# A change to a kernel

A Trainium2 kernel in Tile. Each change is traced through the code before it is run; then its result is given, and at the end why.

## The inputs

From the reference program:

~~~python
D_MODEL = 1024
BATCH = 1
SEQ = 512
DEPTH = 2
GRID_W = 64
CTX_LEN = 256
HEAD_DIM = 64
ATTN_DIM = D_MODEL // 2
N_Q_HEADS = ATTN_DIM // HEAD_DIM
N_KV_HEADS = N_Q_HEADS // 4
Q_PER_KV = N_Q_HEADS // N_KV_HEADS
KV_DIM = N_KV_HEADS * HEAD_DIM
GMLP_DIM = D_MODEL - ATTN_DIM
GMLP_GROUP_DIM = 128
N_GMLP_GROUPS = GMLP_DIM // GMLP_GROUP_DIM
CHUNK = 128
MIX_DIM = ATTN_DIM + GMLP_DIM
IN_DIM = ATTN_DIM + 2 * KV_DIM + 2 * GMLP_DIM
FF_DIM = 4 * D_MODEL
Q_BLOCK = 128
ROPE_THETA = 10000.0
EPS = 1e-6
N_MOD = 6
kernel_name = "hybrid_gmlp_gqa_prefix_dit"
_drawn_inputs = setup_inputs
def setup_inputs(seed: int = 0) -> dict:
    key = jax.random.key(seed)
    ks = jax.random.split(key, 17)
    f32 = jnp.float32
    nrm = lambda k, shape, s: (jax.random.normal(k, shape, f32) * s)
    gain = lambda k, shape: 1.0 + 0.02 * jax.random.normal(k, shape, f32)
    return {
        "x": nrm(ks[0], (BATCH, SEQ, D_MODEL), 1.0),
        "c": nrm(ks[1], (BATCH, D_MODEL), 1.0),
        "ctx": nrm(ks[2], (BATCH, CTX_LEN, D_MODEL), 1.0),
        "c_ctx": nrm(ks[3], (D_MODEL,), 1.0),
        "w_mod": nrm(ks[4], (DEPTH, D_MODEL, N_MOD * D_MODEL), D_MODEL ** -0.5),
        "b_mod": nrm(ks[5], (DEPTH, N_MOD * D_MODEL), 0.02),
        "norm1_g": gain(ks[6], (DEPTH, D_MODEL)),
        "w_in": nrm(ks[7], (DEPTH, D_MODEL, IN_DIM), D_MODEL ** -0.5),
        "q_norm_g": gain(ks[8], (DEPTH, HEAD_DIM)),
        "k_norm_g": gain(ks[9], (DEPTH, HEAD_DIM)),
        "gmlp_norm_g": gain(ks[10], (DEPTH, GMLP_DIM)),
        "w_spatial": nrm(ks[11], (DEPTH, N_GMLP_GROUPS, CHUNK, CHUNK), CHUNK ** -0.5),
        "b_spatial": gain(ks[12], (DEPTH, N_GMLP_GROUPS, CHUNK)),
        "w_out": nrm(ks[13], (DEPTH, MIX_DIM, D_MODEL), MIX_DIM ** -0.5),
        "norm2_g": gain(ks[14], (DEPTH, D_MODEL)),
        "w_ff1": nrm(ks[15], (DEPTH, D_MODEL, FF_DIM), D_MODEL ** -0.5),
        "w_ff2": nrm(ks[16], (DEPTH, FF_DIM, D_MODEL), FF_DIM ** -0.5),
    }
def setup_inputs(seed=0):
    import zlib
    import numpy as np
    out = dict(_drawn_inputs(seed))
    spreads = {}
    factors = {'ctx': 3.367,
     'norm1_g': 4.145,
     'q_norm_g': 8.0,
     'k_norm_g': 8.0,
     'gmlp_norm_g': 7.095,
     'b_spatial': 7.271,
     'norm2_g': 2.863}
    for name, (base, spread) in spreads.items():
        noise = np.random.default_rng([zlib.crc32(name.encode()), seed]).standard_normal(out[name].shape)
        drawn = base * np.exp(spread * noise) if base else spread * noise
        out[name] = __import__('jax').numpy.asarray(drawn.astype(out[name].dtype))
    for name, factor in factors.items():
        out[name] = (out[name] * factor).astype(out[name].dtype)
    return out
~~~

## The kernel

This version passes the check below. Parts that the changes do not touch are left out, as marked.

~~~python
from contextlib import ExitStack
import numpy as np
import concourse.bass as bass
import concourse.tile as tile
from concourse import mybir
from concourse._compat import with_exitstack
F32 = mybir.dt.float32
F32R = mybir.dt.float32r
I32 = mybir.dt.int32
AF = mybir.ActivationFunctionType
ALU = mybir.AluOpType
AX = mybir.AxisListType
D = 1024
KT = 8
SEQ = 512
CTX = 256
T = SEQ + CTX
DEPTH = 2
HD = 64
EPS = 1e-6
GELU_A = 0.044715
GELU_S = GELU_A * float(np.sqrt(2.0 / np.pi))
PK1 = {"c": (0, 8), "cc": (8, 16), "bmod": (16, 112), "ng": (112, 144), "gn": (144, 152), "ident": (152, 280)}
PK2 = {"qg": (0, 64), "kg": (64, 128), "bs": (128, 640)}
PAR = {"QK": 4300.0, "TURN": 3000.0, "G": 10500.0, "T": 3200.0, "TC": 2400.0, "PV": 3500.0, "NC": 18000.0, "REL": 1200.0,
       "NP": 0, "P0": 0.0, "P1": 2850.0, "PC": 0.0, "N0": 1800.0, "N1": 2200.0}
MARKS = []
class Flow:
    def __init__(self):
        self.vt = 0.0
        self.todo = []
        self.n = 0
        self.fillers = []
        self.busy = False
    def defer(self, delay, fn):
        self.n += 1
        self.todo.append((self.vt + delay, self.n, fn))
        self.todo.sort(key=lambda e: e[:2])
    def tick(self, ns=0.0):
        self.vt += ns
        if self.busy:
            return
        self.busy = True
        while self.todo and self.todo[0][0] <= self.vt:
            self.todo.pop(0)[2]()
        self.busy = False
    def fill(self, until):
        while self.vt < until:
            if not self.fillers:
                nxt = min([until] + [e[0] for e in self.todo])
                self.vt = max(self.vt, nxt)
            else:
                try:
                    if next(self.fillers[0]) == "wait":
                        nxt = min([until] + [e[0] for e in self.todo])
                        self.vt = max(self.vt, nxt)
                except StopIteration:
                    self.fillers.pop(0)
            self.tick()
    def fill0(self, until):
        while self.vt < until:
            self.vt = max(self.vt, min([until] + [e[0] for e in self.todo]))
            self.tick()
    def step(self):
        while self.fillers:
            try:
                if next(self.fillers[0]) != "wait":
                    break
                return
            except StopIteration:
                self.fillers.pop(0)
        self.tick()
    def drain(self):
        while self.todo:
            self.fill(self.todo[0][0] + 1e-6)
    def run_fillers(self):
        while self.fillers:
            self.fill(self.vt + 1.0)
FILL0 = "oooooooo" + "mmmo" * 8
EARLY = [f"A{i}" for i in range(7, 3, -1)] + [f"B{i}" for i in range(7)] + ["C0", "C1"] + [f"A{i}" for i in range(7, 3, -1)]
DIRECT = {("mod", 0, j, kb) for j in range(4) for kb in (3,)}
PLAN = (("w0", "w1", "kv", "x0", "x1", "A0", "u2", "A1", "A2", "u3", "B0", "B1", "B2"),
        ("u0", "u1", "A0", "kv", "u2", "A1", "u3", "B0", "B1"))
def block_order():
    o = []
    mod = lambda j: [("mod", 0, j, kb) for kb in range(4)]
    tok = lambda l, g: [("tok", l, g, kb) for kb in range(2)]
    for l in range(DEPTH):
        if l == 0:
            o += mod(0) + mod(2) + tok(0, 0)[:1] + mod(1) + mod(3) + tok(0, 0)[1:]
        else:
            o += tok(l, 0)
        for s in PLAN[l]:
            if s[0] in "uw":
                o.append(("u", l, int(s[1])))
            elif s in ("A0", "B0"):
                o += tok(l, 3 if s == "A0" else 4)
        o += tok(l, 1) + tok(l, 2)
        if l == 0:
            o += mod(4) + mod(5)
            rest = mod(6) + mod(7) + mod(8) + mod(9) + mod(10) + mod(11)
            n = 0
            for c in FILL0:
                if c == "m":
                    o.append(rest.pop(0))
                else:
                    if n % 4 == 0:
                        o.append(("out", 0, 0, n // 4))
                    n += 1
            o += rest
        else:
            o += [("out", l, 0, nb) for nb in range(4)]
        o += [("out", l, 1, nb) for nb in range(4)]
        o += [("ff1", l, m) for m in range(4)]
        for ch in range(8):
            if ch < 7:
                o.append(("ff1", l, ch * 4 + 4))
            o += [("ff2", l, ch, nb) for nb in range(4)]
            if ch < 7:
                o += [("ff1", l, ch * 4 + 4 + i) for i in range(1, 4)]
    return o
@with_exitstack
def trunk(ctx: ExitStack, tc: tile.TileContext, xT, pk1, pk2, rope, wsT, w_mod, w_tok, w_u, w_out, w_ff1, w_ff2, outT):
    nc = tc.nc
    vec, act, pe, pool_e = nc.vector, nc.scalar, nc.tensor, nc.gpsimd
    fl = Flow()
    const = ctx.enter_context(tc.tile_pool(name="const", bufs=1))
    units = ctx.enter_context(tc.tile_pool(name="units", bufs=1))
    ring = ctx.enter_context(tc.tile_pool(name="ring", bufs=1))
    tmp = ctx.enter_context(tc.tile_pool(name="tmp", bufs=1))
    psum = ctx.enter_context(tc.tile_pool(name="psum", bufs=1, space=bass.MemoryType.PSUM))
    seq = [0]
    def nm(s):
        seq[0] += 1
        return f"{s}_{seq[0]}"
    def mark(name):
        MARKS.append((name, nc.next_id()))
    def unit(tag, shape, dt=F32R):
        return units.tile(shape, dt, tag=tag, name=nm(tag))
    def tw(shape, dt=F32):
        return tmp.tile(shape, dt, tag="w", name=nm("w"), bufs=3)
    def tsm(shape, dt=F32):
        return tmp.tile(shape, dt, tag="s", name=nm("s"), bufs=3)
    def tk(shape, dt=F32R):
        return tmp.tile(shape, dt, tag="k", name=nm("k"), bufs=1)
    def small(n, dt=F32, tag="m", bufs=9):
        return tmp.tile([128, n], dt, tag=tag, name=nm(tag), bufs=bufs)
    def pa():
        return psum.tile([128, 1024], F32, tag="a", name=nm("pa"), bufs=2)
    def pb(shape=(128, 512)):
        return psum.tile(list(shape), F32, tag="b", name=nm("pb"), bufs=2)
    def pt(shape=(128, 512)):
        return psum.tile(list(shape), F32, tag="t", name=nm("pt"), bufs=2)
    def mm(out, a, b, start, stop, n):
        pe.matmul(out, a, b, start=start, stop=stop)
        fl.vt += max(n / 2.4, 113.0) + 3.0
    def split(hi, lo, src, eng=None):
        act.copy(hi, src)
        (eng or vec).tensor_tensor(out=lo, in0=src, in1=hi.bitcast(F32), op=ALU.subtract)
    order = block_order()
    dram = {"mod": w_mod, "tok": w_tok, "u": w_u, "out": w_out, "ff1": w_ff1, "ff2": w_ff2}
    state = {"pos": 0, "live": 0, "freed": 0}
    ready = []
    RING = 4
    def pump():
        while state["live"] < RING and state["pos"] < len(order):
            key = order[state["pos"]]
            src = dram[key[0]]
            for i in key[1:]:
                src = src[i]
            if state["pos"] < len(EARLY):
                raw = unit(EARLY[state["pos"]], [128, 1024], F32)
            else:
                raw = ring.tile([128, 1024], F32, tag="raw", name=nm("raw"), bufs=2)
            nc.sync.dma_start(raw, src)
            if key in DIRECT:
                ready.append((key, raw, None))
                state["pos"] += 1
                continue
            hi = ring.tile([128, 1024], F32R, tag="hi", name=nm("hi"), bufs=RING)
            lo = ring.tile([128, 1024], F32R, tag="lo", name=nm("lo"), bufs=RING)
            split(hi, lo, raw)
            ready.append((key, hi, lo))
            state["pos"] += 1
            state["live"] += 1
    def settle():
        state["live"] -= state["freed"]
        state["freed"] = 0
        pump()
    def take(*key):
        if not ready:
            settle()
        k, hi, lo = ready.pop(0)
        assert k == key, (k, key)
        return hi, lo
    def release(n=1):
        state["freed"] += n
        fl.defer(PAR["REL"], settle)
    def rsqrt(v, n):
        sh = small(n, I32)
        vec.tensor_scalar(sh, v.bitcast(I32), 1, None, op0=ALU.logical_shift_right)
        yi = small(n, I32)
        vec.tensor_scalar(yi, sh, -1.0, 1597463007.0, op0=ALU.mult, op1=ALU.add)
        y = yi.bitcast(F32)
        t = small(n)
        for _ in range(3):
            vec.tensor_tensor(out=t, in0=y, in1=y, op=ALU.mult)
            vec.scalar_tensor_tensor(out=t, in0=t, scalar=-0.5, in1=v, op0=ALU.mult, op1=ALU.mult)
            vec.scalar_tensor_tensor(out=y, in0=t, scalar=1.5, in1=y, op0=ALU.add, op1=ALU.mult)
        return y
    c1 = const.tile([128, 280], F32, name="c1")
    nc.sync.dma_start(c1, pk1)
    P1 = lambda k: c1[:, PK1[k][0]:PK1[k][1]]
    ident = P1("ident")
    ones = const.tile([128, 128], F32, name="ones")
    pool_e.memset(ones, 1.0)
    X = [unit(f"X{i}", [128, 2, T], F32) for i in range(4)]
    for i in range(4):
        nc.sync.dma_start(X[i], xT[i])
    xk = lambda k: X[k // 2][:, k % 2, :]
    sc = const.tile([128, 2, 8], F32, name="silu")
    act.activation(sc, c1[:, 0:16], AF.Tanh, scale=0.5)
    vec.scalar_tensor_tensor(out=sc, in0=sc, scalar=1.0, in1=c1[:, 0:16].rearrange("p (c k) -> p c k", c=2), op0=ALU.add, op1=ALU.mult)
    vec.tensor_scalar_mul(sc, sc, 0.5)
    S4f = const.tile([128, 8, 4], F32, name="S4f")
    pool_e.memset(S4f, 0.0)
    S4 = const.tile([128, 8, 4], F32R, name="S4")
    for i in range(2):
        act.copy(S4[:, :, i], sc[:, i, :])
        vec.tensor_copy(S4f[:, :, i], sc[:, i, :])
        vec.tensor_tensor(out=S4[:, :, 2 + i], in0=sc[:, i, :], in1=S4[:, :, i].bitcast(F32), op=ALU.subtract)
    modT = [const.tile([128, 48, 2], F32, name=f"modT{l}") for l in range(DEPTH)]
    Amod = [[const.tile([128, 8, 2], F32, name=f"A{l}{w}") for w in range(2)] for l in range(DEPTH)]
    def mod_chunk(l, j, lag=1200.0):
        ps = pb()
        for kb in range(4):
            hi, lo = take("mod", l, j, kb)
            for k2 in range(2):
                k, c, end = kb * 2 + k2, slice(k2 * 512, (k2 + 1) * 512), kb == 3 and k2 == 1
                if lo is None:
                    mm(ps[0:4, :], S4f[:, k, :], hi[:, c], k == 0, end, 2048)
                else:
                    mm(ps[0:4, :], S4[:, k, :], hi[:, c], k == 0, False, 512)
                    mm(ps[0:4, :], S4[:, k, :], lo[:, c], False, end, 512)
            if lo is not None:
                release()
            if kb < 3:
                yield
        sm = tsm([4, 512])
        act.copy(sm, ps[0:4, :])
        def fin():
            p4 = pt((128, 4, 4))
            for m in range(4):
                pe.transpose(p4[:, m, :], sm[:, m * 128:(m + 1) * 128], ident[0:4, 0:4])
            tb = small(8).rearrange("p (a b) -> p a b", b=2)
            act.copy(tb, p4[:, :, 2:4])
            vec.tensor_tensor(out=tb, in0=p4[:, :, 0:2], in1=tb, op=ALU.add)
            mod_store(l, j, tb)
        if lag:
            fl.defer(lag, fin)
        else:
            fin()
        yield
    def mod_wide(l):
        raw = tk([128, 2, 512], F32)
        for j in range(12):
            acc = unit("C1", [128, 2, 512], F32)
            for k in range(KT):
                w = raw[:, k % 2, :]
                nc.sync.dma_start(w, w_mod[l, j, k // 2][:, (k % 2) * 512:(k % 2) * 512 + 512])
                for cond in range(2):
                    if k == 0:
                        vec.tensor_scalar_mul(acc[:, cond, :], w, sc[:, cond, k:k + 1])
                    else:
                        vec.scalar_tensor_tensor(out=acc[:, cond, :], in0=w, scalar=sc[:, cond, k:k + 1], in1=acc[:, cond, :], op0=ALU.mult, op1=ALU.add)
                yield
            tot = small(8)
            for cond in range(2):
                p4 = pt((128, 4, 128))
                for m in range(4):
                    pe.transpose(p4[:, m, :], acc[:, cond, m * 128:(m + 1) * 128], ident)
                vec.tensor_reduce(out=tot[:, cond * 4:cond * 4 + 4], in_=p4, axis=AX.X, op=ALU.add)
            mod_store(l, j, tot.rearrange("p (b a) -> p a b", b=2))
    def mod_store(l, j, src):
        b0 = PK1["bmod"][0] + l * 48 + j * 4
        vec.tensor_tensor(out=modT[l][:, j * 4:j * 4 + 4, :], in0=src, in1=c1[:, b0:b0 + 4].unsqueeze(2).broadcast_to([128, 4, 2]), op=ALU.add)
        if j // 2 in (1, 4):
            w, k0 = (0 if j // 2 == 1 else 1), (j % 2) * 4
            g0 = PK1["ng"][0] + (l * 2 + w) * 8 + k0
            vec.scalar_tensor_tensor(out=Amod[l][w][:, k0:k0 + 4, :], in0=modT[l][:, j * 4:j * 4 + 4, :], scalar=1.0,
                                     in1=c1[:, g0:g0 + 4].unsqueeze(2).broadcast_to([128, 4, 2]), op0=ALU.add, op1=ALU.mult)
    def run(gen):
        for _ in gen:
            fl.tick()
    class Norm:
        def __init__(self, l, w, off, n, cond):
            self.l, self.w, self.off, self.n, self.cond = l, w, off, n, cond
            self.acc = None
            self.tagn = 1 << (2 * l + w)
        def step(self, k):
            off, n = self.off, self.n
            if k == 0:
                tg = "acc0" if off == 0 else "acc1"
                self.acc = tmp.tile([128, n], F32, tag=tg, name=nm(tg), bufs=1)
                act.activation(self.acc, xk(0)[:, off:off + n], AF.Square)
                return
            sq = tsm([128, n])
            act.activation(sq, xk(k)[:, off:off + n], AF.Square)
            eng = pool_e if k < 7 and PAR["NP"] & self.tagn else vec
            eng.tensor_tensor(out=self.acc, in0=self.acc, in1=sq, op=ALU.add)
        def sums(self, *others):
            every = (self,) + others
            ps = pt()
            o = 0
            for a in every:
                for t in range(a.n // 128):
                    pe.matmul(ps[:, o:o + 1], a.acc[:, t * 128:(t + 1) * 128], ones[:, 0:1], start=True, stop=True)
                    o += 1
            v = small(o)
            vec.tensor_scalar(v, ps[:, 0:o], 1.0 / D, EPS, op0=ALU.mult, op1=ALU.add)
            r = rsqrt(v, o)
            o = 0
            for a in every:
                a.diag(r[:, o:o + a.n // 128])
                o += a.n // 128
        def diag(self, r):
            nt = self.n // 128
            self.dg = tw([128, nt, 128])
            vec.tensor_tensor(out=self.dg, in0=ident.unsqueeze(1).broadcast_to([128, nt, 128]), in1=r.unsqueeze(2).broadcast_to([128, nt, 128]), op=ALU.mult)
        def bcast(self):
            self.bc = pt()
            pe.matmul(self.bc[:, 0:self.n], ones, self.dg.rearrange("p a b -> p (a b)"), start=True, stop=True)
        def apply(self, h, ks=range(KT)):
            l, w, off, n, cond = self.l, self.w, self.off, self.n, self.cond
            for k in ks:
                t = tsm([128, n])
                B = modT[l][:, w * 24 + k, cond:cond + 1]
                vec.scalar_tensor_tensor(out=t, in0=xk(k)[:, off:off + n], scalar=Amod[l][w][:, k, cond:cond + 1], in1=self.bc[:, 0:n], op0=ALU.mult, op1=ALU.mult)
                act.activation(h[k][:, 0, off:off + n], t, AF.Identity, bias=B)
                vec.scalar_tensor_tensor(out=h[k][:, 1, off:off + n], in0=t, scalar=B, in1=h[k][:, 0, off:off + n].bitcast(F32), op0=ALU.add, op1=ALU.subtract)
        def finish_later(self, h, d1=None):
            def one():
                self.sums()
                fl.defer(d1 or PAR["N1"], two)
            def two():
                self.bcast()
                self.apply(h)
            fl.defer(PAR["N0"], one)
    class TokProj:
        def __init__(self, l, grp, h, npair, sink):
            self.h, self.npair, self.sink, self.left = h, npair, sink, npair
            self.key = ("tok", l, grp)
            self.wb = {}
        def passes(self, k):
            if k // 4 not in self.wb:
                self.wb[k // 4] = take(*self.key, k // 4)
            hi, lo = self.wb[k // 4]
            c = slice((k % 4) * 256, (k % 4 + 1) * 256)
            hk = self.h[k]
            return lambda ts: ((hk[:, 0, ts], hi[:, c]), (hk[:, 0, ts], lo[:, c]), (hk[:, 1, ts], hi[:, c]))
        def bank(self, tp):
            ps = pb((128, 2, 256))
            self.left -= 1
            for t in range(2):
                ts = slice((tp * 2 + t) * 128, (tp * 2 + t + 1) * 128)
                for k in range(KT):
                    for i, (a, b) in enumerate(self.passes(k)(ts)):
                        mm(ps[:, t, :], a, b, k == 0 and i == 0, k == KT - 1 and i == 2, 256)
                    if k % 4 == 3:
                        if self.left == 0 and t == 1:
# ... lines 371 to 387 left out
    DENSE = {0: ((0, 384), (384, 384)), 1: ((0, 512),)}
    def fm_mms(dst, pairs, off, n):
        tot, i = 3 * len(pairs), 0
        for whi, wlo, rhi, rlo in pairs:
            for a, b in ((whi, rhi), (whi, rlo), (wlo, rhi)):
                mm(dst, a, b[:, off:off + n], i == 0, i == tot - 1, n)
                i += 1
    def w8(wb, R):
        whi, wlo = wb
        return [(whi[:, k * 128:k * 128 + 128], wlo[:, k * 128:k * 128 + 128], R[k][:, 0, :], R[k][:, 1, :]) for k in range(KT)]
    def w4(wb, m, R):
        whi, wlo = wb
        o = (m % 2) * 128
        return [(whi[:, k * 256 + o:k * 256 + o + 128], wlo[:, k * 256 + o:k * 256 + o + 128], R[k][:, 0, :], R[k][:, 1, :]) for k in range(4)]
    def layer(l, h, nxt, kv=None, kv0=0):
        last = l == DEPTH - 1
        TQ = SEQ if last else T
        NP = TQ // 256
        dense = DENSE[l]
        nd, dn = len(dense), dense[0][1]
        k2 = const.tile([128, 640], F32, tag="k2", name=nm("k2"))
# ... lines 409 to 412 left out
        G = const.tile([128, 2, 2, 4, 64], F32, tag="G", name=nm("G"))
# ... lines 414 to 422 left out
        V = unit("B2", [128, 6, 2, 128])
        Q = []
        def qk(ps4, tp, nh, which):
            sq = tsm([128, 2, nh, 64])
            act.activation(sq, ps4, AF.Square)
            ss = small(2 * nh)
            vec.tensor_reduce(out=ss.rearrange("p (a b) -> p a b", b=nh), in_=sq, axis=AX.X, op=ALU.add)
            t1 = tw([128, 2, nh, 64])
            if tp < 2:
                bcast = lambda a: a.unsqueeze(2).broadcast_to([128, 2, nh, a.shape[-1]])
                vec.tensor_tensor(out=t1, in0=ps4, in1=bcast(G[:, which, 0, tp * 2:tp * 2 + 2, :]), op=ALU.mult)
                t2 = tsm([128, 2, nh, 64])
                for hf in range(2):
                    o, i = slice(hf * 32, hf * 32 + 32), slice(32 - hf * 32, 64 - hf * 32)
                    vec.tensor_tensor(out=t2[:, :, :, o], in0=ps4[:, :, :, i], in1=bcast(G[:, which, 1, tp * 2:tp * 2 + 2, o]), op=ALU.mult)
                vec.tensor_tensor(out=t1, in0=t1, in1=t2, op=ALU.add)
            else:
                g = P2(("qg", "kg")[which]).unsqueeze(1).unsqueeze(1).broadcast_to([128, 2, nh, 64])
                vec.tensor_tensor(out=t1, in0=ps4, in1=g, op=ALU.mult)
            vec.tensor_scalar(ss, ss, 1.0 / HD, EPS, op0=ALU.mult, op1=ALU.add)
            r = rsqrt(ss, 2 * nh)
            vec.tensor_tensor(out=t1, in0=t1, in1=r.rearrange("p (a b) -> p a b", b=nh).unsqueeze(3).broadcast_to([128, 2, nh, 64]), op=ALU.mult)
            return t1
        def stack(t1, nh, which):
            stk = tk([128, 2, nh, 192 if which else 128])
            act.copy(stk[:, :, :, 0:64], t1)
            vec.tensor_tensor(out=stk[:, :, :, 64:128], in0=t1, in1=stk[:, :, :, 0:64].bitcast(F32), op=ALU.subtract)
            if which:
                act.copy(stk[:, :, :, 128:192], t1)
            return stk
        def turn(stk, tp, plan):
            for dst, hs in plan:
                p = pt()
                for i, (hh, c0) in enumerate(hs):
                    for t in range(2):
                        o = i * 256 + t * 128
                        pe.transpose(p[:, o:o + 128], stk[:, t, hh, c0:c0 + 128].bitcast(F32), ident)
                act.copy(dst[:, :, tp * 256:tp * 256 + 256], p.rearrange("p (h t) -> p h t", h=2))
            fl.vt += 110.0 * 4 * len(plan)
        def turned(t1, nh, which, tp, plan):
            def one():
                stk = stack(t1, nh, which)
                fl.defer(PAR["TURN"], lambda: turn(stk, tp, plan))
            fl.defer(PAR["QK"], one)
        def sink_kv(tp, ps):
            t1 = qk(ps[:, :, 0:128].rearrange("p t (h d) -> p t h d", d=64), tp, 2, 1)
            vps = ps[:, :, 128:256].rearrange("p t (h d) -> p t h d", d=64)
            vd = V[:, tp * 2:tp * 2 + 2]
            act.copy(vd[:, :, :, 0:64], vps)
            vec.tensor_tensor(out=vd[:, :, :, 64:128], in0=vps, in1=vd[:, :, :, 0:64].bitcast(F32), op=ALU.subtract)
            turned(t1, 2, 1, tp, [(kA, [(0, 0), (1, 0)]), (kB, [(0, 64), (1, 64)])])
        def sink_q(grp):
            def f(tp, ps):
                if tp == 0:
                    Q.extend(unit(f"B{3 + grp * 2 + i}", [128, 2, T]) for i in range(2))
                t1 = qk(ps.rearrange("p t (h d) -> p t h d", d=64), tp, 4, 0)
                turned(t1, 4, 0, tp, [(Q[grp * 2 + i], [(2 * i, 0), (2 * i + 1, 0)]) for i in range(2)])
            return f
        mark('kv%d' % l)
        if kv is None:
            kv = TokProj(l, 0, h, 3, None)
        kv.sink = sink_kv
        kv.wide(range(kv0, KT))
        U = [unit(f"C{i}", [128, 2, T], F32) for i in range(2)]
        def gelu2(dst, src, shape):
            t = tsm(shape)
            act.activation(t, src, AF.Square)
            vec.scalar_tensor_tensor(out=t, in0=t, scalar=1.0 / GELU_A, in1=src, op0=ALU.add, op1=ALU.mult)
            act.activation(t, t, AF.Tanh, scale=GELU_S)
            if dst is None:
                dst = t
            vec.scalar_tensor_tensor(out=dst, in0=t, scalar=1.0, in1=src, op0=ALU.add, op1=ALU.mult)
            return dst
        upart = {}
        def u_part(m, part):
            off, n = ((0, SEQ), (SEQ, CTX))[part]
            if part == 0:
                upart[m] = (take("u", l, m), pa())
            wb, ps = upart[m]
            fm_mms(ps[:, off:off + n], w8(wb, h), off, n)
            if part:
                release()
            fl.tick()
            gelu2(U[m // 2][:, m % 2, off:off + n], ps[:, off:off + n], [128, n])
        def u_tile(m):
            wb = take("u", l, m)
            ps = pb() if nd == 1 and m < 2 else pa()
            for i, (off, n) in enumerate(dense):
                fm_mms(ps[:, i * 512:i * 512 + n], w8(wb, h), off, n)
                if i == nd - 1:
                    release()
                fl.tick()
                gelu2(U[m // 2][:, m % 2, off:off + n], ps[:, i * 512:i * 512 + n], [128, n])
        wr = ring.tile([128, 512], F32, tag="raw", name=nm("raw"), bufs=2)
        nc.sync.dma_start(wr, wsT[l])
        ws = const.tile([128, 2, 512], F32R, tag="ws", name=nm("ws"))
        split(ws[:, 0, :], ws[:, 1, :], wr)
        vec.tensor_scalar_mul(P2("bs"), P2("bs"), 0.5)
        gnh = const.tile([128, 4], F32, tag="gnh", name=nm("gnh"))
        g0 = PK1["gn"][0] + l * 4
        vec.tensor_scalar_mul(gnh, c1[:, g0:g0 + 4], 0.5)
        nvg = [0]
        def sink_g(gp):
            def f(tp, ps):
                v = gelu2(None, ps.rearrange("p t n -> p (t n)"), [128, 512])
                st = small(24, tag="bn", bufs=2).rearrange("p (a b) -> p a b", b=6)
                mv = small(8, tag="mv", bufs=2).rearrange("p (a b) -> p a b", b=2)
                for i in range(4):
                    vec.bn_stats(out=st[:, i, :], in_=v[:, i * 128:i * 128 + 128])
                    vec.bn_aggr(out=mv[:, i, :], in_=st[:, i, :])
                ve = small(4)
                vec.tensor_scalar(ve, mv[:, :, 1], 4 * EPS, None, op0=ALU.add)
                r = rsqrt(ve, 4)
                for i in range(4):
                    vec.tensor_scalar(v[:, i * 128:i * 128 + 128], v[:, i * 128:i * 128 + 128], mv[:, i, 0:1], r[:, i:i + 1], op0=ALU.subtract, op1=ALU.mult)
                vg = unit(("B5", "B6")[nvg[0] % 2], [128, 2, 512])
                nvg[0] += 1
                split(vg[:, 0, :], vg[:, 1, :], v)
                def mixing():
                    mx = pt((128, 2, 256))
                    for g in range(2):
                        for t in range(2):
                            c = slice(t * 256 + g * 128, t * 256 + g * 128 + 128)
                            w = slice((gp * 2 + g) * 128, (gp * 2 + g) * 128 + 128)
                            for i, (a, b) in enumerate(((0, 0), (0, 1), (1, 0))):
                                mm(mx[:, g, t * 128:t * 128 + 128], vg[:, a, c], ws[:, b, w], i == 0, i == 2, 128)
                    e = tsm([128, 2, 256])
                    for g in range(2):
                        G_ = gp * 2 + g
                        vec.scalar_tensor_tensor(out=e[:, g, :].rearrange("p (t q) -> p t q", t=2), in0=mx[:, g, :].rearrange("p (t q) -> p t q", t=2),
                                                 scalar=gnh[:, G_:G_ + 1], in1=P2("bs")[:, G_ * 128:G_ * 128 + 128].unsqueeze(1).broadcast_to([128, 2, 128]),
                                                 op0=ALU.mult, op1=ALU.add)
                    u = U[gp][:, :, tp * 256:tp * 256 + 256]
                    pool_e.tensor_tensor(out=u, in0=e, in1=u, op=ALU.mult)
                fl.defer(PAR["G"], mixing)
            return f
        gproj = {}
        for s in PLAN[l]:
            mark(s + '_%d' % l)
            if s[0] == "u":
                u_tile(int(s[1]))
            elif s[0] in "wx":
                u_part(int(s[1]), "wx".index(s[0]))
            elif s == "kv":
                kv.bank(2)
            else:
                gp = "AB".index(s[0])
                if s[1] == "0":
                    gproj[gp] = TokProj(l, 3 + gp, h, NP, sink_g(gp))
                gproj[gp].bank(int(s[1]))
        for g in range(2):
            mark('q%d_%d' % (g, l))
            qp = TokProj(l, 1 + g, h, NP, sink_q(g))
            for tp in range(NP):
                qp.bank(tp)
        GM = []
        def make_gm():
            for g in range(4):
                gm = unit(f"A{g}", [128, 2, T])
                src = U[g // 2][:, g % 2, 0:TQ]
                act.copy(gm[:, 0, 0:TQ], src)
                (pool_e if g > 1 else vec).tensor_tensor(out=gm[:, 1, 0:TQ], in0=src, in1=gm[:, 0, 0:TQ].bitcast(F32), op=ALU.subtract)
                GM.append(gm)
        def gate(i, m, off, n, src):
            for a, b, cond in ((0, SEQ, 0), (SEQ, T, 1)):
                s, e = max(a, off), min(b, off + n)
                if s < e:
                    xs = xk(m)[:, s:e]
                    vec.scalar_tensor_tensor(out=xs, in0=src[:, s - off:e - off], scalar=modT[l][:, i * 8 + m, cond:cond + 1], in1=xs, op0=ALU.mult, op1=ALU.add)
        def proj4(keys, R, i, passes, bank, post=None, gates=None):
            wbs = {}
            for pi, parts in enumerate(passes):
# ... lines 595 to 614 left out
        def attn_tile(j, blk, hh, qt, st):
# ... lines 616 to 630 left out
            rv = small(1)
            vec.reciprocal(rv, sm)
            if hh == 0:
                st["rc", qt] = small(128, tag="rc", bufs=4)
            pool_e.tensor_copy(st["rc", qt][:, hh * 64:hh * 64 + 64], rv.broadcast_to([128, 64]))
            def second():
                if qt == 0:
                    st[hh] = (unit(f"A{4 + 2 * hh}", [128, nkt, 256]), unit(f"A{5 + 2 * hh}", [128, nkt, 256]))
                pth, ptl = st[hh]
                d = slice(qt * 128, qt * 128 + 128)
                step = min(3, nkt)
                for k0 in range(0, nkt, step):
                    tp_ = pt()
                    for kt in range(k0, k0 + step):
                        pe.transpose(tp_[:, (kt - k0) * 128:(kt - k0) * 128 + 128], p[:, kt * 128:kt * 128 + 128], ident)
                    src = tp_[:, 0:step * 128].rearrange("p (a b) -> p a b", b=128)
                    act.copy(pth[:, k0:k0 + step, d], src)
                    vec.tensor_tensor(out=ptl[:, k0:k0 + step, d], in0=src, in1=pth[:, k0:k0 + step, d].bitcast(F32), op=ALU.subtract)
                fl.vt += 110.0 * nkt
                if qt == 1:
                    fl.defer(PAR["PV"], third)
            def third():
                if hh == 0:
                    st["mix"] = tmp.tile([128, 256], F32, tag="mix", name=nm("mix"), bufs=1)
                mix = st["mix"]
                pth, ptl = st[hh]
                o = pb()
                n = 0
                for kt in range(nkt):
                    for s in (pth, ptl):
                        mm(o[:, 0:256], V[:, koff // 128 + kt, kvh, :], s[:, kt, :], n == 0, n == 2 * nkt - 1, 256)
                        n += 1
                if hh == 1:
                    for q in range(2):
                        pe.matmul(o[:, 256 + q * 128:384 + q * 128], st["rc", q], ident, start=True, stop=True)
                    fl.vt += 220.0
                t = tmp.tile([64, 256], F32, tag="pv", name=nm("pv"), bufs=1)
                act.copy(t, o[64:128, 0:256])
                vec.tensor_tensor(out=mix[hh * 64:hh * 64 + 64, :], in0=o[0:64, 0:256], in1=t, op=ALU.add)
                if hh == 1:
                    vec.tensor_tensor(out=mix, in0=o[:, 256:512], in1=mix, op=ALU.mult)
                    b = slice(blk * 256, blk * 256 + 256)
                    split(Q[j][:, 0, b], Q[j][:, 1, b], mix)
                    done[ctxq] += 1
            fl.defer(PAR["T"] if not ctxq else PAR["TC"], second)
        def attention(blks, period):
            goal = fl.vt
            for j in range(4):
                for blk in blks:
                    st = {}
                    for hh in range(2):
                        for qt in range(2):
                            attn_tile(j, blk, hh, qt, st)
                            fl.tick()
                            if last:
                                goal += period
                                fl.fill(goal)
                            else:
                                goal = max(goal, fl.vt) + period
                                fl.step()
                                fl.fill0(goal)
        def gm_out():
            make_gm()
            yield from proj4(("out", l, 0), GM, 2, [dense], "b")
        def mods(js):
            for j in js:
                yield from mod_chunk(0, j)
        def mixed(a, b):
            for c in FILL0:
                next(a if c == "o" else b)
                yield
            yield from a
            yield from b
# ... lines 704 to 711 left out
        def finish2(nr):
            if not h2:
                h2.extend(unit(f"A{k}", [128, 2, T]) for k in range(8))
            nr.finish_later(h2)
        def outpost(m, off):
            nr = n2[off]
            nr.step(m)
            if m == 7:
                if done[0] == 8:
                    finish2(nr)
                else:
                    held.append(nr)
        fl.fillers = [gm_out(), proj4(("out", l, 1), Q, 2, [[p[0:2]] for p in order2], "b", outpost, gates)]
# ... lines 725 to 737 left out
        H = {}
        def relu2(m, src, off, n):
            hd = H[m]
            r = tw([128] + list(src.shape[1:]))
            act.activation(r, src, AF.Relu)
            hi = hd[:, 0, off:off + n]
            lo = hd[:, 1, off:off + n]
            if len(src.shape) == 3:
                hi, lo = (a.rearrange("p (a b) -> p a b", a=src.shape[1]) for a in (hi, lo))
            act.activation(hi, r, AF.Square)
            vec.tensor_tensor(out=r, in0=r, in1=r, op=ALU.mult)
            vec.tensor_tensor(out=lo, in0=r, in1=hi.bitcast(F32), op=ALU.subtract)
# ... lines 750 to 788 left out
        def more(n=1):
            for _ in range(n):
                if wide is not None:
                    next(wide, None)
        for ch in range(8):
# ... lines 794 to 796 left out
            R = [H.pop(ch * 4 + kk) for kk in range(4)]
# ... lines 798 to 807 left out
                def post(m, off):
                    nr = n1[off]
                    nr.step(m)
                    if m == 7:
                        if not nxt:
                            nxt.extend(unit(f"A{k}", [128, 2, T]) for k in range(8))
                        nr.finish_later(nxt, None if off == 0 else PAR["NC"])
# ... lines 815 to 841 left out
    layer(0, h0, h1, kv0, 0)
    layer(1, h1, None)
_ORDER = ["xT", "pk1", "pk2", "rope", "wsT", "w_mod", "w_tok", "w_u", "w_out", "w_ff1", "w_ff2"]
def _layout(x, c, ctx, c_ctx, w_mod, b_mod, norm1_g, w_in, q_norm_g, k_norm_g, gmlp_norm_g, w_spatial, b_spatial,
            w_out, norm2_g, w_ff1, w_ff2):
    A = lambda a: np.asarray(a)
    C = np.ascontiguousarray
    f = np.float32
    L = DEPTH
    o = {}
    xt = np.concatenate([A(x)[0].T, A(ctx)[0].T], axis=1)
    o["xT"] = C(xt.reshape(4, 2, 128, T).transpose(0, 2, 1, 3))
    col = lambda v: A(v).reshape(-1, 128).T
    ng = np.stack([A(norm1_g), A(norm2_g)], 1)
    o["pk1"] = C(np.concatenate([col(A(c)[0]), col(c_ctx), col(b_mod), col(ng), col(gmlp_norm_g), np.eye(128, dtype=f)], axis=1))
    perm = np.arange(64).reshape(2, 2, 16).transpose(1, 0, 2).reshape(64)
    rows = lambda a: np.broadcast_to(a[:, None, :], (L, 128, a.shape[-1]))
    o["pk2"] = C(np.concatenate([rows(A(q_norm_g)[:, perm]), rows(A(k_norm_g)[:, perm]), rows(A(b_spatial).reshape(L, 512))], axis=2))
    r = np.repeat(np.arange(SEQ // 64, dtype=f), 64)
    cl = np.tile(np.arange(64, dtype=f), SEQ // 64)
    inv = (10000.0 ** (-np.arange(16, dtype=f) / 16)).astype(f)
    ang = np.stack([r[:, None] * inv, cl[:, None] * inv], axis=1).astype(f).reshape(4, 128, 32)
    o["rope"] = C(np.stack([np.cos(ang), np.sin(ang)]).astype(f).transpose(2, 0, 1, 3))
    o["wsT"] = C(A(w_spatial).transpose(0, 3, 1, 2).reshape(L, 128, 512))
    o["w_mod"] = C(A(w_mod).reshape(L, 4, 2, 128, 12, 512).transpose(0, 4, 1, 3, 2, 5).reshape(L, 12, 4, 128, 1024))
    w = A(w_in)
    wq = w[:, :, 0:512].reshape(L, D, 8, 64)[..., perm].reshape(L, D, 512)
    wk = w[:, :, 512:640].reshape(L, D, 2, 64)[..., perm].reshape(L, D, 128)
    wt = np.concatenate([wk, w[:, :, 640:768], wq, w[:, :, 1280:1792]], axis=2)
    o["w_tok"] = C(wt.reshape(L, 2, 4, 128, 5, 256).transpose(0, 4, 1, 3, 2, 5).reshape(L, 5, 2, 128, 1024))
    o["w_u"] = C(w[:, :, 768:1280].reshape(L, 8, 128, 4, 128).transpose(0, 3, 2, 1, 4).reshape(L, 4, 128, 1024))
# ... lines 873 to 877 left out
def kernel(**inputs):
# ... lines 879 to 883 left out
    for name in _ORDER:
        a = lay[name]
        arrays[f"in_{name}"] = a
        args.append(nc.dram_tensor(f"in_{name}", a.shape, mybir.dt.from_np(a.dtype), kind="ExternalInput").ap())
    out = nc.dram_tensor("out_T", (8, 128, SEQ), F32, kind="ExternalOutput").ap()
# ... lines 889 to 894 left out
~~~

## The check

Each version is built for the chip and then run in the instruction-level simulator with its race detector on. The run must end, and the outputs must be finite and agree with the reference within bounds. A version can fail by a data race, a semaphore race, a deadlock, NaN or inf, wrong values, a read of memory that it has not written, or a refusal by the build. The simulator fills memory that was never written with NaN and refuses most reads of bytes that still belong to an earlier tile. Tile gives a tile its slot at its first write; tiles of one tag take their slots in the order in which the code first writes them, while other ready work may be reordered; a deadlock over slots is found when the kernel is built.

## Change 1, to the kernel above

~~~diff
--- before.py
+++ after.py
@@ -20,10 +20,9 @@
 EPS = 1e-6
 GELU_A = 0.044715
 GELU_S = GELU_A * float(np.sqrt(2.0 / np.pi))
-PK1 = {"c": (0, 8), "cc": (8, 16), "bmod": (16, 112), "ng": (112, 144), "gn": (144, 152), "ident": (152, 280)}
+PK1 = {"c": (0, 8), "cc": (8, 16), "bmod": (16, 112), "ng": (112, 144), "gn": (144, 152), "ident": (152, 280), "sel": (280, 282)}
 PK2 = {"qg": (0, 64), "kg": (64, 128), "bs": (128, 640)}
-PAR = {"QK": 4300.0, "TURN": 3000.0, "G": 10500.0, "T": 3200.0, "TC": 2400.0, "PV": 3500.0, "NC": 18000.0, "REL": 1200.0,
-       "NP": 0, "P0": 0.0, "P1": 2850.0, "PC": 0.0, "N0": 1800.0, "N1": 2200.0}
+PAR = {'QK0': 4300.0, 'QK1': 4300.0, 'TURN0': 3000.0, 'TURN1': 3000.0, 'G0': 10500.0, 'G1': 10500.0, 'T0': 3200.0, 'T1': 3200.0, 'TC': 2400.0, 'PV0': 3500.0, 'PV1': 3500.0, 'NC': 18000.0, 'REL': 1200.0, 'NP': 14, 'P0': 0.0, 'P1': 2850.0, 'PC': 0.0, 'N001': 1800.0, 'N010': 1800.0, 'N011': 1800.0, 'N101': 2200.0, 'N110': 2200.0, 'N111': 2200.0}
 MARKS = []
 class Flow:
     def __init__(self):
@@ -78,9 +77,8 @@
             self.fill(self.vt + 1.0)
 FILL0 = "oooooooo" + "mmmo" * 8
 EARLY = [f"A{i}" for i in range(7, 3, -1)] + [f"B{i}" for i in range(7)] + ["C0", "C1"] + [f"A{i}" for i in range(7, 3, -1)]
-DIRECT = {("mod", 0, j, kb) for j in range(4) for kb in (3,)}
 PLAN = (("w0", "w1", "kv", "x0", "x1", "A0", "u2", "A1", "A2", "u3", "B0", "B1", "B2"),
-        ("u0", "u1", "A0", "kv", "u2", "A1", "u3", "B0", "B1"))
+        ("u0", "u1", "u3", "A0", "A1", "kv", "u2", "B0", "B1"))
 def block_order():
     o = []
     mod = lambda j: [("mod", 0, j, kb) for kb in range(4)]
@@ -168,14 +166,18 @@
             src = dram[key[0]]
             for i in key[1:]:
                 src = src[i]
-            if state["pos"] < len(EARLY):
-                raw = unit(EARLY[state["pos"]], [128, 1024], F32)
+            early = EARLY[state["pos"]] if state["pos"] < len(EARLY) else None
+            if early:
+                raw = unit(early, [128, 1024], F32)
+            elif key[0] == "mod":
+                raw = ring.tile([128, 1024], F32, tag="hi", name=nm("hi"), bufs=RING)
             else:
                 raw = ring.tile([128, 1024], F32, tag="raw", name=nm("raw"), bufs=2)
             nc.sync.dma_start(raw, src)
-            if key in DIRECT:
+            if key[0] == "mod":
                 ready.append((key, raw, None))
                 state["pos"] += 1
+                state["live"] += early is None
                 continue
             hi = ring.tile([128, 1024], F32R, tag="hi", name=nm("hi"), bufs=RING)
             lo = ring.tile([128, 1024], F32R, tag="lo", name=nm("lo"), bufs=RING)
@@ -208,7 +210,7 @@
             vec.scalar_tensor_tensor(out=t, in0=t, scalar=-0.5, in1=v, op0=ALU.mult, op1=ALU.mult)
             vec.scalar_tensor_tensor(out=y, in0=t, scalar=1.5, in1=y, op0=ALU.add, op1=ALU.mult)
         return y
-    c1 = const.tile([128, 280], F32, name="c1")
+    c1 = const.tile([128, 282], F32, name="c1")
     nc.sync.dma_start(c1, pk1)
     P1 = lambda k: c1[:, PK1[k][0]:PK1[k][1]]
     ident = P1("ident")
@@ -218,44 +220,33 @@
     for i in range(4):
         nc.sync.dma_start(X[i], xT[i])
     xk = lambda k: X[k // 2][:, k % 2, :]
-    sc = const.tile([128, 2, 8], F32, name="silu")
-    act.activation(sc, c1[:, 0:16], AF.Tanh, scale=0.5)
-    vec.scalar_tensor_tensor(out=sc, in0=sc, scalar=1.0, in1=c1[:, 0:16].rearrange("p (c k) -> p c k", c=2), op0=ALU.add, op1=ALU.mult)
+    sc = const.tile([128, 8, 2], F32, name="silu")
+    cin = c1[:, 0:16].rearrange("p (c k) -> p k c", c=2)
+    act.activation(sc, cin, AF.Tanh, scale=0.5)
+    vec.scalar_tensor_tensor(out=sc, in0=sc, scalar=1.0, in1=cin, op0=ALU.add, op1=ALU.mult)
     vec.tensor_scalar_mul(sc, sc, 0.5)
-    S4f = const.tile([128, 8, 4], F32, name="S4f")
-    pool_e.memset(S4f, 0.0)
-    S4 = const.tile([128, 8, 4], F32R, name="S4")
-    for i in range(2):
-        act.copy(S4[:, :, i], sc[:, i, :])
-        vec.tensor_copy(S4f[:, :, i], sc[:, i, :])
-        vec.tensor_tensor(out=S4[:, :, 2 + i], in0=sc[:, i, :], in1=S4[:, :, i].bitcast(F32), op=ALU.subtract)
     modT = [const.tile([128, 48, 2], F32, name=f"modT{l}") for l in range(DEPTH)]
     Amod = [[const.tile([128, 8, 2], F32, name=f"A{l}{w}") for w in range(2)] for l in range(DEPTH)]
     def mod_chunk(l, j, lag=1200.0):
         ps = pb()
         for kb in range(4):
-            hi, lo = take("mod", l, j, kb)
+            w = take("mod", l, j, kb)[0]
             for k2 in range(2):
-                k, c, end = kb * 2 + k2, slice(k2 * 512, (k2 + 1) * 512), kb == 3 and k2 == 1
-                if lo is None:
-                    mm(ps[0:4, :], S4f[:, k, :], hi[:, c], k == 0, end, 2048)
-                else:
-                    mm(ps[0:4, :], S4[:, k, :], hi[:, c], k == 0, False, 512)
-                    mm(ps[0:4, :], S4[:, k, :], lo[:, c], False, end, 512)
-            if lo is not None:
+                k = kb * 2 + k2
+                q = (k % 4) * 32
+                pe.matmul(ps[q:q + 32, :], sc[:, k, :].unsqueeze(1).broadcast_to([128, 16, 2]), w[:, k2 * 512:(k2 + 1) * 512], start=k < 4, stop=k >= 4)
+            fl.vt += 490.0
+            if l or j > 3:
                 release()
             if kb < 3:
                 yield
-        sm = tsm([4, 512])
-        act.copy(sm, ps[0:4, :])
+        sm = tsm([128, 512])
+        act.copy(sm, ps)
         def fin():
-            p4 = pt((128, 4, 4))
+            p4 = pt((128, 4, 2))
             for m in range(4):
-                pe.transpose(p4[:, m, :], sm[:, m * 128:(m + 1) * 128], ident[0:4, 0:4])
-            tb = small(8).rearrange("p (a b) -> p a b", b=2)
-            act.copy(tb, p4[:, :, 2:4])
-            vec.tensor_tensor(out=tb, in0=p4[:, :, 0:2], in1=tb, op=ALU.add)
-            mod_store(l, j, tb)
+                pe.matmul(p4[:, m, :], sm[:, m * 128:(m + 1) * 128], P1("sel"), start=True, stop=True)
+            mod_store(l, j, p4)
         if lag:
             fl.defer(lag, fin)
         else:
@@ -270,9 +261,9 @@
                 nc.sync.dma_start(w, w_mod[l, j, k // 2][:, (k % 2) * 512:(k % 2) * 512 + 512])
                 for cond in range(2):
                     if k == 0:
-                        vec.tensor_scalar_mul(acc[:, cond, :], w, sc[:, cond, k:k + 1])
+                        vec.tensor_scalar_mul(acc[:, cond, :], w, sc[:, k, cond:cond + 1])
                     else:
-                        vec.scalar_tensor_tensor(out=acc[:, cond, :], in0=w, scalar=sc[:, cond, k:k + 1], in1=acc[:, cond, :], op0=ALU.mult, op1=ALU.add)
+                        vec.scalar_tensor_tensor(out=acc[:, cond, :], in0=w, scalar=sc[:, k, cond:cond + 1], in1=acc[:, cond, :], op0=ALU.mult, op1=ALU.add)
                 yield
             tot = small(8)
             for cond in range(2):
@@ -341,11 +332,11 @@
         def finish_later(self, h, d1=None):
             def one():
                 self.sums()
-                fl.defer(d1 or PAR["N1"], two)
+                fl.defer(d1 or PAR["N1%d%d" % (self.l, self.w)], two)
             def two():
                 self.bcast()
                 self.apply(h)
-            fl.defer(PAR["N0"], one)
+            fl.defer(PAR["N0%d%d" % (self.l, self.w)], one)
     class TokProj:
         def __init__(self, l, grp, h, npair, sink):
             self.h, self.npair, self.sink, self.left = h, npair, sink, npair
@@ -462,8 +453,8 @@
         def turned(t1, nh, which, tp, plan):
             def one():
                 stk = stack(t1, nh, which)
-                fl.defer(PAR["TURN"], lambda: turn(stk, tp, plan))
-            fl.defer(PAR["QK"], one)
+                fl.defer(PAR["TURN%d" % l], lambda: turn(stk, tp, plan))
+            fl.defer(PAR["QK%d" % l], one)
         def sink_kv(tp, ps):
             t1 = qk(ps[:, :, 0:128].rearrange("p t (h d) -> p t h d", d=64), tp, 2, 1)
             vps = ps[:, :, 128:256].rearrange("p t (h d) -> p t h d", d=64)
@@ -554,7 +545,7 @@
                                                  op0=ALU.mult, op1=ALU.add)
                     u = U[gp][:, :, tp * 256:tp * 256 + 256]
                     pool_e.tensor_tensor(out=u, in0=e, in1=u, op=ALU.mult)
-                fl.defer(PAR["G"], mixing)
+                fl.defer(PAR["G%d" % l], mixing)
             return f
         gproj = {}
         for s in PLAN[l]:
@@ -648,7 +639,7 @@
                     vec.tensor_tensor(out=ptl[:, k0:k0 + step, d], in0=src, in1=pth[:, k0:k0 + step, d].bitcast(F32), op=ALU.subtract)
                 fl.vt += 110.0 * nkt
                 if qt == 1:
-                    fl.defer(PAR["PV"], third)
+                    fl.defer(PAR["PV%d" % l], third)
             def third():
                 if hh == 0:
                     st["mix"] = tmp.tile([128, 256], F32, tag="mix", name=nm("mix"), bufs=1)
@@ -672,7 +663,7 @@
                     b = slice(blk * 256, blk * 256 + 256)
                     split(Q[j][:, 0, b], Q[j][:, 1, b], mix)
                     done[ctxq] += 1
-            fl.defer(PAR["T"] if not ctxq else PAR["TC"], second)
+            fl.defer(PAR["T%d" % l] if not ctxq else PAR["TC"], second)
         def attention(blks, period):
             goal = fl.vt
             for j in range(4):
@@ -853,7 +844,7 @@
     o["xT"] = C(xt.reshape(4, 2, 128, T).transpose(0, 2, 1, 3))
     col = lambda v: A(v).reshape(-1, 128).T
     ng = np.stack([A(norm1_g), A(norm2_g)], 1)
-    o["pk1"] = C(np.concatenate([col(A(c)[0]), col(c_ctx), col(b_mod), col(ng), col(gmlp_norm_g), np.eye(128, dtype=f)], axis=1))
+    o["pk1"] = C(np.concatenate([col(A(c)[0]), col(c_ctx), col(b_mod), col(ng), col(gmlp_norm_g), np.eye(128, dtype=f), np.tile(np.eye(32, 2, dtype=f), (4, 1))], axis=1))
     perm = np.arange(64).reshape(2, 2, 16).transpose(1, 0, 2).reshape(64)
     rows = lambda a: np.broadcast_to(a[:, None, :], (L, 128, a.shape[-1]))
     o["pk2"] = C(np.concatenate([rows(A(q_norm_g)[:, perm]), rows(A(k_norm_g)[:, perm]), rows(A(b_spatial).reshape(L, 512))], axis=2))
~~~

### Trace

1. The hunks, in order.
- `PK1` gains `"sel": (280, 282)`. `PAR` is split per layer with the same delays, and `NP` goes from 0 to 14.
- `DIRECT` is removed. `PLAN[1]` is reordered.
- `pump`: every `mod` block skips `split`. A non-early `mod` block lands in tag `hi` and raises `live`.
- `c1` widens to 282 columns.
- `sc` becomes [128, 8, 2]; `S4` and `S4f` go. `mod_chunk` writes `ps[q:q + 32, :]` of a tag `b` bank; `sm` is [128, 512]; `p4` is (128, 4, 2), written by matmuls with `sel`.
- `mod_wide` indexes `sc[:, k, cond:cond + 1]`.
- `finish_later`, `turned`, `sink_g`, `second`, `attn_tile` use the new keys.
- `_layout` appends the two `sel` columns.

2. Keys. Does every lookup exist? `N0%d%d` and `N1%d%d` exist for (l, w) = (0,1), (1,0), (1,1). The printed callers of `finish_later` are `finish2` (second norm, w = 1) and `post` (next layer, (1,0)). Key (0,0) is absent; the first norm is in lines left out. `QK`, `TURN`, `G`, `T`, `PV` exist for 0 and 1.

3. `sel` and `sc`. `pk1` has 8+8+96+32+8+128+2 = 282 columns, matching `c1`; the DMA writes all of them. `np.eye(32, 2)` tiled four times sets `sel[32q + c, c] = 1`. `cin` maps column c*8+k to [k, c], and `mod_wide` reads it that way round. `act.activation(sc, cin, ...)` writes all of `sc` before any read.

4. Accumulation in `mod_chunk`. k = 0,1,2,3 go to q = 0,32,64,96 with `start=True`; k = 4..7 go to the same quadrants with `start=False`, `stop=True`. Does a later start clear an earlier group's bits? The Trainium skill, "PSUM — Partial Sum Buffer", states that the zero region is the bank times the quadrants written, and that groups in different quadrants of one bank are independent. Each matmul writes exactly 32 partitions, so k = 1 leaves quadrant 0 alone and k = 4 adds onto k = 0. All 128 × 512 values are written before `act.copy(sm, ps)`. Rows 32q and 32q+1 hold conditions 0 and 1, so the `sel` matmul sums four partial sums per condition: `p4[:, m, c]`, the layout `mod_store` expects. The four `p4` matmuls are single groups on disjoint columns. `mod_store` takes one PSUM input. `tsm([128, 512])` is 2 KiB per partition, as in `gelu2`.

5. Operand legality. All four tiles use K = 128, so these are column tiles, with the output at partitions 0/32/64/96 as "TensorE: Matmul & The Clock Gate" of the Trainium skill requires. The stationary operand is fp32 with a zero-step middle dimension [128, 16, 2]. Whether the build accepts a zero step there, the Trainium skill does not say. That stays open.

6. Ring accounting. The order starts mod(0) at positions 0–3, mod(2) 4–7, one `tok` at 8, mod(1) 9–12, mod(3) 13–16. `EARLY` has 4+7+2+4 = 17 entries, positions 0–16. So all sixteen blocks with j ≤ 3 are early, add nothing to `live`, and `if l or j > 3` gives them no release. Blocks with j ≥ 4 add one and release one. The counts balance. Positions 13–16 reuse tags A7..A4, whose first tiles are freed by the mod(0) matmuls, which depend on nothing later.

7. Slots of `hi` and `lo`. A late `mod` block takes a `hi` slot only; `live` ≤ 4 still bounds `hi`, and `lo` is used less. Its DMA writes `hi` from the sync queue and waits for the matmul readers of an already released block, which are earlier in code. Size is 4 KiB in both dtypes. No cycle appears there.

8. `PLAN[1]`: u0, u1, u3, A0, A1, kv, u2, B0, B1. `block_order` and the loop both walk `PLAN[l]`, so `take` keys agree: u0, u1, u3, tok 3, u2, tok 4. The hazard is `mixing`, which does `u = e * u` on `U[gp]` in code order. For gp = 0 it needs u0, u1: both precede A0. For gp = 1 it needs u2, u3: u3 is third, u2 precedes B0. Neither `gelu2` write follows a mixing of the same `U`.

9. `live` under the new order. After `kv.wide`, the two tok(1,0) blocks stay live until the bank with `left == 0`. `left` starts at 3; the release line and `wide` are left out. If they are held until `kv.bank(2)`: u0, u1, u3 each take one slot and release; A0 and A1 hold two, total 4. At A0 `passes` takes block 0 then block 1; a deferred `settle` subtracts u3's freed count, so live is 2 plus two new blocks. A1 has `left == 0` (NP = 2) and releases. u2 then pumps. In the old order `kv` also ran with tok 3 held, reaching 4. `ready.pop(0)` finds an entry each time.

10. PSUM tags. `pb() if nd == 1 and m < 2 else pa()`: u0, u1 take tag `b`, u3 takes `a`. The text suggests `wide` holds `a` tiles for two kv banks; those lines are left out. u3 on tag `a` now comes before `kv.bank(2)`. If the `a` tiles are freed by their sinks, already issued in `wide`, u3 only waits for them; the layer 0 plan already puts `u_part` on `pa()` before `kv`. No cycle is visible in the printed lines.

11. `vg` on B5/B6. A0 → B5, A1 → B6, B0 → B5, B1 → B6. B0's `split` has to wait for A0's `mixing`; it is no hazard if that is issued earlier in code, 10500 of virtual time after A0. A bank costs 48 × 116 = 5568; u at n = 512 costs 24 × 216.3 = 5192. Between A0's sink and B0's: A1 5568 + kv 5568 + u2 5192, with a tick in u2, well over 10500. B1 against A1: kv + u2 = 10760 ≥ 10500 at u2's tick. Both close. Q's B5/B6 after B0, B1 is unchanged.

12. Tag `k` (bufs 1). The kv bank's `stack` and `turn` fall 4300 and 7300 after its sink, during u2 and B0; the first q stack comes after B1 and a q bank. Earlier kv stacks from `wide` finish during u0–u3. The `kv` step moved later by one bank net, and still clears.

13. `NP` = 14 sets bits 2, 4, 8: GpSimd adds `acc += sq` for k = 1..6, all in SBUF fp32, same partitions per core. Tile orders the k = 7 vector add after them. `sq` rotates over three `s` slots and is freed by the pool add, which depends only on earlier activations and the earlier adds into `acc`. Less virtual time in `mod_chunk` (490 per block, against about 865) shifts layer 0 deferrals later in code; tag `w` and `s` overlaps depend on left-out lines and are not traced.

14. Forecast. No certain fault was found. The riskiest new access is the quadrant-wise accumulation in `ps`, closed by `q = (k % 4) * 32` with `start=k < 4`. Open points: a build refusal of the broadcast fp32 stationary operand, then a slot deadlock from the shifted timing. A pass is expected.

Verdict before the run: it passes the check (chance of passing: 62 in 100).

### Result

The version was refused by the build.

~~~text
AssertionError: matmul: the stationary operand (lhsT) lowers to [[16, 128], [0, 16], [1, 2]], which must be a [K, M] pattern with exactly one free dimension (got 3 dims including the partition dim); slice or rearrange lhsT so its free dims merge (the compiler back end: "RHS AP can only have one free dimension")
  line 881, in kernel: trunk(tc, *args, out)
  line 820, in trunk: run(mod_chunk(0, 0, 0.0))
  line 284, in run: for _ in gen:
  line 237, in mod_chunk: pe.matmul(ps[q:q + 32, :], sc[:, k, :].unsqueeze(1).broadcast_to([128, 16, 2]), w[:, k2 * 512:(k2 + 1) * 512], start=k < 4, stop=k >= 4)
~~~

## Trying a fix

Step 5 left the zero step open; the message settles it. `sc[:, k, :].unsqueeze(1).broadcast_to([128, 16, 2])`, added to `mod_chunk`, lowers to 128 partitions of row 16, then `[0, 16]` and `[1, 2]`. The two free dimensions cannot merge: 16 repeats with step 0 would need step 2. A stationary operand may have only one. The repair needs 32 columns with one step, so that every row of `ps` is written before `act.copy(sm, ps)`. `sel` reads only rows 32q and 32q+1, so the other 30 columns need only be finite. A 46-column buffer supplies them: the window at 2k starts with block k's two values, followed by later ones or zeros. That takes fewer bytes than eight separate 32-column copies.

~~~diff
--- before.py
+++ after.py
@@ -221,5 +221,7 @@
         nc.sync.dma_start(X[i], xT[i])
     xk = lambda k: X[k // 2][:, k % 2, :]
-    sc = const.tile([128, 8, 2], F32, name="silu")
+    scw = const.tile([128, 46], F32, name="silu")
+    pool_e.memset(scw[:, 16:46], 0.0)
+    sc = scw[:, 0:16].rearrange("p (k c) -> p k c", c=2)
     cin = c1[:, 0:16].rearrange("p (c k) -> p k c", c=2)
     act.activation(sc, cin, AF.Tanh, scale=0.5)
@@ -235,5 +237,5 @@
                 k = kb * 2 + k2
                 q = (k % 4) * 32
-                pe.matmul(ps[q:q + 32, :], sc[:, k, :].unsqueeze(1).broadcast_to([128, 16, 2]), w[:, k2 * 512:(k2 + 1) * 512], start=k < 4, stop=k >= 4)
+                pe.matmul(ps[q:q + 32, :], scw[:, 2 * k:2 * k + 32], w[:, k2 * 512:(k2 + 1) * 512], start=k < 4, stop=k >= 4)
             fl.vt += 490.0
             if l or j > 3:
~~~

Each window is [128, 32] with step 1; the last ends at column 46, and all 46 columns are written. Unused rows of `ps` hold finite sums that `sel` multiplies by zero. The buffer needs 184 bytes per partition, against 320 for the old `sc`, `S4` and `S4f`. The remaining risk is a second fault behind the refusal: slots under the shifted deferrals and the new layer 1 plan, which rest on left-out lines. A pass is more likely than not. Chance of passing: 66 in 100.

The patched version passed the check.

The run confirms that the `[128, 32]` windows of `scw` are accepted and that the shifted schedule and new plan pass; it was not run on a chip. The patch cures the fault and keeps the whole change. It gives up the 16 equal copies: rows of `ps` that `sel` zeroes now hold other finite sums. The forecast's 320 bytes are those of the kernel before change 1; `sc` alone took 64 in the failing version.

## Why change 1 failed

The rule comes from the message: the stationary operand of a matmul must be a [K, M] pattern with exactly one free dimension. The earlier kernel never broke it, since `S4[:, k, :]` and `S4f[:, k, :]` had one contiguous free dim of 4. The build refuses the failing version, so no program exists and nothing reaches a chip.

The trace in hindsight. Step 5 reached the operand: "The stationary operand is fp32 with a zero-step middle dimension [128, 16, 2]", and left it with "That stays open." It asked about the zero step and never counted free dims. The other printed stationary operands have one free dim (`a.acc[:, t * 128:(t + 1) * 128]`, `ones`), and a matmul computes `lhsT.T @ rhs`, a 2-D form. Step 14 listed the refusal first among open points, then said "A pass is expected", although this matmul is traced at once and on every schedule. Step 13's "about 865" per block fits only the split blocks (4 × 216.3); the old `DIRECT` blocks cost 2 × 856.3, about 1713. Step 12's "moved later by one bank net" is also short: both `u3` and `A1` moved ahead of `kv`, so it moved later by one u tile and one bank (5192 + 5568). Its 7300 for the `turn` is too early: the `stack` due at 4300 runs only at the tick after `u2`'s matmuls, at 5192 or later, and the `turn` is deferred 3000 from there, to 8192 at the earliest. None of these slips bears on the refusal, and the patched version passed with both the delays and the plan unchanged.

To carry over. When a change hands a matmul a broadcast or rearranged view as its stationary operand, write out the [step, count] pairs and check that the free dims merge into one; a zero-step repeat over a run longer than one element does not merge.
